# A change to a kernel

A Trainium2 kernel in raw Bass. Each change is traced through the code before it is run; then its result is given, and at the end why.

## The inputs

From the reference program:

~~~python
D_MODEL = 1024
BATCH = 1
SEQ = 512
DEPTH = 1
MLSTM_HEADS = 4
MLSTM_HEAD_DIM = D_MODEL // 8
MLSTM_WIDTH = MLSTM_HEADS * MLSTM_HEAD_DIM
HGRN_HEADS = 4
HGRN_HEAD_DIM = D_MODEL // 8
HGRN_WIDTH = HGRN_HEADS * HGRN_HEAD_DIM
MIX_WIDTH = MLSTM_WIDTH + HGRN_WIDTH
CONV_WIDTH = 4
MLSTM_CHUNK = 64
HGRN_CHUNK = 16
D_FF = ((8 * D_MODEL // 3 + 255) // 256) * 256
FFN_RESIDUAL_WEIGHT = 0.5
EPS = 1e-6
N_MOD = 9
M_NEG = -1e30
PROJ_SPLITS = [MLSTM_WIDTH, MLSTM_WIDTH, MLSTM_WIDTH, MLSTM_WIDTH, 2 * MLSTM_HEADS,
               HGRN_WIDTH, HGRN_WIDTH, HGRN_WIDTH, HGRN_WIDTH]
PROJ_WIDTH = sum(PROJ_SPLITS)
PROJ_IDX = list(np.cumsum(PROJ_SPLITS)[:-1])
DEPTH_2 = 2
GRID_W = 64
N_MIXERS = 2
NA_HEADS = 16
NA_HEAD_DIM = D_MODEL // NA_HEADS
NA_KH = 8
NA_KW = 16
DA_HEADS = 8
DA_HEAD_DIM = D_MODEL // (2 * DA_HEADS)
Q_BLOCK = 128
T5_BUCKETS = 32
T5_MAX_DIST = 128
D_FF_2 = 2816
CONV_WIDTH_2 = 3
PLE_DIM = 256
N_NORMS = 5
N_A_LAYERS = (DEPTH_2 + 1) // 2
def setup_inputs(seed=0):
    out = dict(first_inputs(seed))
    for name, value in second_inputs(seed + 1).items():
        if name != "x":
            out[name + "_2"] = value
    return out
def setup_inputs(seed=0):
    import zlib
    import numpy as np
    out = dict(_drawn_inputs(seed))
    spreads = {}
    factors = {'ffn1_pre_g': 4.535,
     'ffn1_post_g': 5.387,
     'mlstm_conv_b': 37.939,
     'hgrn_norm_g': 13.445,
     'ffn2_pre_g': 4.961,
     'ffn2_post_g': 6.058,
     't5_table_2': 8.0,
     'ffn_conv_b_2': 3.868,
     'mlstm_norm_g': 4.097,
     'da_subln_g_2': 7.377,
     'hgrn_lb_logits': 3.153}
    for name, (base, spread) in spreads.items():
        noise = np.random.default_rng([zlib.crc32(name.encode()), seed]).standard_normal(out[name].shape)
        drawn = base * np.exp(spread * noise) if base else spread * noise
        out[name] = __import__('jax').numpy.asarray(drawn.astype(out[name].dtype))
    for name, factor in factors.items():
        out[name] = (out[name] * factor).astype(out[name].dtype)
    return out
~~~

## The kernel

This version passes the check below. Parts that the changes do not touch are left out, as marked.

~~~python
from contextlib import ExitStack
import numpy as np
import concourse.bass as bass
from concourse import mybir
F32 = mybir.dt.float32
F32R = mybir.dt.float32r
U8 = mybir.dt.uint8
ALU = mybir.AluOpType
ACT = mybir.ActivationFunctionType
P = 128
D = 1024
S = 512
KT = D // P
F = 2816
FT = F // P
UC = 256
UNIT = KT * UC
J = F // UC
# ... lines 19 to 25 stand in the diff
BIG = 1e30
LAMBDA_INIT = 0.8 - 0.6 * float(np.exp(-0.3))
BIAS_ROW = 1024
LEVELS = 9
CHUNKS = ((0, 8), (8, 8), (16, 6))
VECS = (("c", 8), ("ada_b", 72), ("ffn1_pre", 8), ("ffn1_post", 8), ("mix_pre", 8), ("mix_post", 8),
        ("ffn2_pre", 8), ("ffn2_post", 8), ("conv_w", 32), ("conv_b", 8), ("mnorm", 4), ("hnorm", 4),
        ("lb", 8), ("norm_g", 80), ("subln", 1), ("fconv_w", 132), ("fconv_b", 44))
VOFF = {}
_at = 0
for _name, _n in VECS:
    VOFF[_name] = _at
    _at += _n
NVEC = _at
class Steps:
    def __init__(self, eng, sem):
        self.eng, self.sem, self.n, self.reg, self.k = eng, sem, 0, None, 0
    def step(self, ins):
        ins.then_inc(self.sem, 1)
        self.n += 1
    def wait(self):
        self.eng.wait_ge(self.sem, self.n if self.reg is None else self.reg * self.k + self.n)
    def do(self, ins):
        self.step(ins)
        self.wait()
# ... lines 51 to 56 left out
def build(nc, A, out):
    ctx = ExitStack()
    with ctx:
        def sb(name, shape, dt=F32, where=ctx):
            return where.enter_context(nc.sbuf_tensor(name, shape, dt))
        def sem(name):
            return ctx.enter_context(nc.semaphore(name))
# ... lines 64 to 69 stand in the diff
        wh = sb("wh", [P, 2, UNIT], F32R)
        wl = sb("wl", [P, 2, UNIT], F32R)
        A2 = sb("tmpA", [P, 2, S])
        B2 = sb("tmpB", [P, 2, S + 4])
        C2 = sb("tmpC", [P, 2, S])
        acc = sb("acc", [P, S])
        R = sb("rstd", [P, S])
        vec = sb("vec", [P, NVEC])
        small = sb("small", [64, 8])
# ... lines 79 to 84 stand in the diff
        coef = sb("coef", [P, 6, KT])
# ... lines 86 to 91 stand in the diff
        with ExitStack() as c:
# ... lines 93 to 102 stand in the diff
            mo = sb("mo", [P, NH, S], F32, c)
            hq = sb("hq", [P, NH, S], F32, c)
            hk = sb("hk", [P, NH, S], F32, c)
            hf = sb("hf", [P, NH, S], F32, c)
            hv = sb("hv", [P, TT, S], F32, c)
            hg = sb("hg", [P, NH, S], F32, c)
# ... lines 109 to 130 left out
        G = [ctx.enter_context(nc.psum_tensor(f"G{i}", [P, S], F32)) for i in range(4)]
        X = [ctx.enter_context(nc.psum_tensor(f"X{i}", [P, S], F32)) for i in range(4)]
        loaded = [sem("loaded0"), sem("loaded1")]
        ada_done = sem("ada_done")
        hi = sem("hi")
        lo = sem("lo")
# ... lines 137 to 156 stand in the diff
        gate_out = sem("gate_out")
        up_out = sem("up_out")
        hidh_ready = sem("hidh_ready")
# ... lines 160 to 174 left out
        wexp = sem("wexp")
        wdiag = sem("wdiag")
# ... lines 177 to 183 left out
        lv_m = sem("lv_m")
        lv_p = sem("lv_p")
        lv_c = sem("lv_c")
# ... lines 187 to 193 stand in the diff
        o_ready = sem("o_ready")
        att_s = sem("att_s")
        att_m = sem("att_m")
# ... lines 197 to 208 left out
        dve_sem = sem("dve_steps")
# ... lines 210 to 215 left out
        units = []
# ... lines 217 to 230 left out
        for layer in range(2):
# ... lines 232 to 248 left out
        def unit_dma(n):
            name, i = units[n]
            slot = raw[:, n % 2, :]
# ... lines 252 to 273 left out
        NORMS = ["pre", "post", "pre", "post", "pre", "post"] + ["pre", "post", "pre", "post", "pre"] * 2
        PRE = [NORMS[:e].count("pre") for e in range(len(NORMS))]
        POST = [NORMS[:e].count("post") for e in range(len(NORMS))]
        def pre_scale(e):
            if e < 6:
                i = PRE[e]
                return coef[:, i, :], mod[:, 24 * i:24 * i + 8]
            layer, w = divmod(e - 6, 5)
            at = VOFF["norm_g"] + (layer * 5 + w) * 8
            return vec[:, at:at + 8], None
# ... lines 284 to 301 left out
        def raw3(s):
            return raw[:, s, :].rearrange("p (k n) -> p k n", n=UC)
# ... lines 304 to 309 left out
        def head_bank(x):
            return G[2] if x < 2 * NH else G[x % 2]
        def OHI(x):
            return x + 1 if x < 2 * NH else x + 17
        rows_dram = nc.dram_tensor("t5_rows", (8, BIAS_ROW), F32, kind="Internal").ap()
        block = ctx.enter_context(nc.Block())
        @block.sync
        def _(sp):
# ... lines 318 to 334 stand in the diff
                dst, src = unit_dma(n)
                sp.dma_start(dst, src).then_inc(loaded[n % 2], 16)
            n = 0
            while n < NU:
# ... lines 339 to 349 stand in the diff
                    n += 1
            sp.wait_ge(h_ready, H_END)
            sp.dma_start(out.rearrange("(k p) t -> p k t", p=P), h[:, :, :]).then_inc(out_sem, 16)
            sp.wait_ge(out_sem, 16)
# ... lines 354 to 359 stand in the diff
                for k in range(KT):
# ... lines 361 to 386 stand in the diff
                if layer == 1:
                    pool.wait_ge(rows_out, 16)
                pool.wait_ge(done, DONE(UB[f"qkv{layer}"] - 1))
                for b in range(heads):
                    n = first + b
                    if b >= 2:
# ... lines 393 to 421 stand in the diff
            vecs, consts = A["vecs"], A["consts"]
            act.dma_start(vec[:, :], vecs).then_inc(consts_in, 16)
            act.dma_start(small[:, :], A["small"]).then_inc(consts_in, 16)
            act.dma_start(cst[:, :], consts).then_inc(consts_in, 16)
            act.dma_start(A2[:, :, :], A["levels"].rearrange("p (a s) -> p a s", a=2)).then_inc(consts_in, 16)
            act.dma_start(onehot[:, :], A["onehot"]).then_inc(consts_in, 16)
            act.dma_start(t5[:, :], A["t5_table_2"]).then_inc(consts_in, 16)
            act.dma_start(h[:, :, :], A["xT"].rearrange("(k p) t -> p k t", p=P)).then_inc(x_in, 16)
            act.wait_ge(consts_in, 96)
            nc.scalar.activation(silc[:, :], vec[:, VOFF["c"]:VOFF["c"] + KT], ACT.Silu).then_inc(setup_act, 1)
# ... lines 432 to 448 stand in the diff
                n = KT * e + k
# ... lines 450 to 463 stand in the diff
                for k in range(KT):
                    act.wait_ge(h_ready, h_base(e) + k + 1)
                    if next_squares:
                        square(e + 1, k, h[:, k, :])
            def product_out(e, q, n, yo):
                act.wait_ge(done, DONE(n))
                for i in range(2):
                    nc.scalar.activation(yo[:, 2 * q + i, :], G[2 * (q % 2) + i][:, :], ACT.Copy)\
                        .then_inc(yo_ready, 1)
                act.wait_ge(yo_ready, KT * POST[e] + 2 * q + 2)
                for i in range(2):
                    square(e, 2 * q + i, yo[:, 2 * q + i, :])
# ... lines 476 to 482 stand in the diff
                            if i == 0:
                                act.wait_ge(conv_ready, j * 2 + (FT * (f - 2) + 2))
                            x = nc.scalar.activation(B2[:, i, 1:S + 1], G[i][:, :], ACT.Copy)
                        else:
                            if i == 0:
# ... lines 488 to 494 stand in the diff
                            act.wait_ge(conv_ready, j * 2 + (FT * (f - 2) + i + 3))
                            b = vec[:, VOFF["fconv_b"] + FT * (f - 2):VOFF["fconv_b"] + FT * (f - 1)]
                            nc.scalar.activation(A2[:, i, :], C2[:, i, :], ACT.Gelu_apprx_tanh,
                                                 bias=b[:, bass.ds(j * 2 + i, 1)]).then_inc(sg_ready, 1)
                    act.wait_ge(up_out, j + (J * f + 2))
# ... lines 500 to 508 left out
            def product(name, e, yo):
                for i in range(4):
                    n = UB[name] + i
                    split_hi(n + 1, (n + 1) % 2)
                    product_out(e, i, n, yo)
# ... lines 514 to 521 stand in the diff
            def mix():
                u = UB["mix"]
                nconv = 0
                for i, (kind, half) in enumerate(MIX):
# ... lines 526 to 529 left out
                    act.wait_ge(done, DONE(n))
                    bank = G[2 * (i % 2):2 * (i % 2) + 2]
                    for t in range(2):
                        c = 2 * half + t
                        if kind in "qk":
                            if nconv + t >= 2:
                                act.wait_ge(mconv, nconv + t - 1)
                            nc.scalar.activation(B2[:, t, 3:S + 3], bank[t][:, :], ACT.Copy).then_inc(evac, 1)
                        elif kind in ("v", "hi"):
                            dst = (mv if kind == "v" else hv)[:, 2 * t:2 * t + 2, half * UC:(half + 1) * UC]
                            nc.scalar.activation(dst, bank[t][:, :].rearrange("p (a c) -> p a c", a=2),
                                                 ACT.Copy).then_inc(evac, 1)
# ... lines 542 to 544 left out
                        else:
                            dst, fn = {"hf": (hk, ACT.Sigmoid), "hq": (hq, ACT.Silu), "mo": (mo, ACT.Sigmoid),
                                       "hg": (hg, ACT.Silu)}[kind]
                            nc.scalar.activation(dst[:, c, :], bank[t][:, :], fn).then_inc(evac, 1)
                    if kind in "qk":
                        for t in range(2):
# ... lines 551 to 553 left out
                            nc.scalar.activation(mqk[:, tile, :], C2[:, t, :], ACT.Silu, bias=b).then_inc(msilu, 1)
# ... lines 555 to 558 left out
                nc.scalar.activation(C2[0:4, 1, :], C2[0:4, 1, :], ACT.Ln, bias=1.0).then_inc(row_l, 1)
                for t in range(NH):
                    act.wait_ge(fg_ready, t + 1)
                    nc.scalar.activation(hf[:, t, :], hf[:, t, :], ACT.Ln).then_inc(ln_ready, 1)
                for x in range(NH):
                    for j in range(TT):
# ... lines 565 to 569 left out
                        nc.scalar.activation(C2[:, n % 2, 0:w], B2[:, n % 2, 0:w], ACT.Exp, scale=-1.0)\
                            .then_inc(wexp, 1)
# ... lines 572 to 574 left out
                    nc.scalar.activation(B2[:, 1, 0:S], G[1][:, :], ACT.Abs).then_inc(em_ready, 1)
                    head_norm(x)
                    head_hi(x, x, x)
                for x in range(NH):
                    for i in range(1, LEVELS + 1):
# ... lines 580 to 587 left out
                        nc.scalar.activation(ex[:, :, 1, :], d[:, :, 1, :], ACT.Exp).then_inc(lv_e, 1)
                    head_norm(NH + x)
                    head_hi(NH + x, NH + x, NH + x)
            def qkv(layer):
                name = f"qkv{layer}"
                for i in range(12):
                    n = UB[name] + i
                    split_hi(n + 1, (n + 1) % 2)
                    act.wait_ge(done, DONE(n))
                    for t in range(2):
                        bank = G[2 * (i % 2) + t]
# ... lines 599 to 601 left out
                        elif i < 8:
                            nc.scalar.activation(ak[:, 2 * (i - 4) + t, :], bank[:, :], ACT.Copy).then_inc(evac, 1)
# ... lines 604 to 628 left out
            def na_hi(x):
                r = 64 * (x % 2)
                act.wait_ge(att_o, x + 1)
                nc.scalar.activation(yh[r:r + 64, x // 2, :], G[x % 2][r:r + 64, :], ACT.Copy).then_inc(o_hi, 1)
# ... lines 633 to 645 left out
            def ple(layer, e):
# ... lines 647 to 649 left out
                nc.scalar.activation(ph[:, :, :], p32[:, :, :], ACT.Copy).then_inc(ph_ready, 1)
                name = f"gate{layer}"
                for i in range(4):
                    n = UB[name] + i
                    split_hi(n + 1, (n + 1) % 2)
                    act.wait_ge(done, DONE(n))
# ... lines 656 to 658 left out
                if UB[f"proj{layer}"] + 1 < NU:
                    n = UB[f"proj{layer}"] + 1
                    split_hi(n, n % 2)
                    for k in range(KT):
                        act.wait_ge(h_ready, h_base(e) + k + 1)
                        square(e + 1, k, h[:, k, :])
# ... lines 665 to 675 stand in the diff
            post(3, True)
            pre(4)
            ffn(1, 5)
            post(5, True)
# ... lines 680 to 695 left out
        def _(dve):
# ... lines 697 to 703 left out
            nc.vector.tensor_tensor(lamc[0:64, 1:2], small[:, 2:3], small[:, 3:4], ALU.mult).then_inc(setup_dve, 1)
            dve.wait_ge(setup_act, 2)
            st.do(nc.vector.tensor_tensor(lbc[:, 1, :], lbv[:, 0:4], lbv[:, 4:8], ALU.add))
            st.do(nc.vector.reciprocal(lbc[:, 2, :], lbc[:, 1, :]))
            st.step(nc.vector.tensor_tensor(lbc[:, 0, :], lbv[:, 0:4], lbc[:, 2, :], ALU.mult))
            st.do(nc.vector.tensor_tensor(lbc[:, 1, :], lbv[:, 4:8], lbc[:, 2, :], ALU.mult))
            dve.wait_ge(setup_act, 3)
            st.do(nc.vector.tensor_tensor(lamc[:, 2:3], lamc[:, 1:2], lamc[:, 0:1], ALU.subtract))
# ... lines 712 to 742 stand in the diff
                        .then_inc(y_ready, 1)
# ... lines 744 to 756 stand in the diff
                    nc.vector.scalar_tensor_tensor(h[:, k, :], A2[:, k % 2, :], c[:, k:k + 1], h[:, k, :],
                                                   ALU.mult, ALU.add).then_inc(h_ready, 1)
            def ffn(f):
                u, conv, tb = UB[f"ffn{f}"], f >= 2, FT * f
                if conv:
                    dve.wait_ge(y_ready, KT * (PRE[E_PRE[f"ffn{f}"]] + 1))
# ... lines 763 to 769 left out
                with dve.Fori(0, J) as j:
                    st.enter(j, 4 if conv else 0)
                    split_lo(u + 1, (u + 1) % 2, j)
                    if conv:
                        dve.wait_ge(gate_out, j + (J * f + 2))
# ... lines 775 to 783 left out
                    dve.wait_ge(done, j * 2 + DONE(u + 1))
                    for i in range(2):
                        if conv:
                            dve.wait_ge(sg_ready, j * 2 + (FT * (f - 2) + i + 1))
                        elif i == 0:
                            dve.wait_ge(gate_out, j + (J * f + 2))
# ... lines 790 to 798 left out
                for s in range(12):
                    n = u + 2 * J + s + 1
                    split_lo(n, n % 2)
            def product(name):
                for i in range(4):
                    n = UB[name] + i + 1
# ... lines 805 to 813 stand in the diff
                else:
                    st.do(nc.vector.scalar_tensor_tensor(o, o, gain, R[:, :], ALU.mult, ALU.mult))
                    nc.vector.tensor_tensor(o, o, gate, ALU.mult).then_inc(ho2_ready, 1)
# ... lines 817 to 822 left out
            def mix():
                u, ev = UB["mix"], EV["mix"]
                dve.wait_ge(y_ready, KT * (PRE[2] + 1))
# ... lines 826 to 851 left out
                nc.vector.tensor_scalar(xf, xf, small[0:4, 5:6], None, ALU.add).then_inc(row_x, 1)
# ... lines 853 to 870 left out
                nc.vector.tensor_copy(uT[:, :], X[1][:, 0:TT * NH]).then_inc(uT_ready, 1)
                dve.wait_ge(uT_ready, 1)
                for x in range(NH):
                    for j in range(TT):
# ... lines 875 to 877 left out
                        if n >= 2:
                            dve.wait_ge(wexp, n - 1)
# ... lines 880 to 883 left out
                        dve.wait_ge(wdiag, n + 1)
# ... lines 885 to 897 left out
                for x in range(NH):
                    dve.wait_ge(ln_ready, x + 1)
                    if x:
                        dve.wait_ge(nd_mm, NH + x)
# ... lines 902 to 905 left out
                    def copy_level(i):
                        n = (LEVELS + 1) * x + i
                        dve.wait_ge(lv_p, n + 1)
                        bank = X[2 + n % 2]
# ... lines 910 to 944 left out
                    nc.vector.tensor_copy(A2[:, x % 2, :], G[0][:, :]).then_inc(ho_ready, 1)
                    g = vec[:, VOFF["hnorm"] + x:VOFF["hnorm"] + x + 1]
                    head_norm(NH + x, g, hg[:, x, :], NH + x)
            def bias(b):
                dve.wait_ge(flip_mm, b + 1)
                for i, w in ((0, 512), (1, NAB - 512)):
                    dst = nbias[:, b % 2, 512 * i:512 * i + w]
                    src = G[2 + i][:, 0:w]
                    if b < 16:
                        ins = nc.vector.tensor_tensor(
# ... lines 955 to 960 left out
            def add_bias(n, band, qt):
# ... lines 962 to 967 left out
                nc.vector.tensor_tensor_reduce(out=pb[:, s, :], in0=X[n % 2][:, :], in1=nbias[:, band % 2, c:c + S],
                                               scale=1.0, scalar=3.0e38, op0=ALU.add, op1=ALU.min,
# ... lines 970 to 994 left out
            def attend_da():
                dve.wait_ge(evac, EV["qkv1"] + 24)
                for step in range(32 + 5):
# ... lines 998 to 1005 left out
                    if 0 <= t < 32:
# ... lines 1007 to 1013 left out
                        nc.vector.scalar_tensor_tensor(pb[:, s, :], pb[:, s + 1, :], sm[:, 17 + s:18 + s],
                                                       pb[:, s, :], ALU.mult, ALU.add).then_inc(att_p, 1)
                    if step >= 8 and step % 4 == 0:
                        x = (step - 8) // 4
                        dve.wait_ge(att_o, 16 + x + 1)
                        nc.vector.tensor_copy(A2[:, x % 2, :], G[x % 2][:, :]).then_inc(ho_ready, 1)
# ... lines 1020 to 1024 left out
            def ple(layer, e):
# ... lines 1026 to 1034 left out
                for t in range(KT):
                    if t % 2 == 0:
                        dve.wait_ge(done, DONE(u) - 3 + t // 2)
                    nc.vector.tensor_tensor(A2[:, t % 2, :], G[t % 4][:, :], pgate[:, t, :], ALU.mult)\
                        .then_inc(pj, 1)
                    dve.wait_ge(pj, KT * layer + t + 1)
                    nc.vector.tensor_tensor(h[:, t, :], h[:, t, :], A2[:, t % 2, :], ALU.add).then_inc(h_ready, 1)
                if u + 1 < NU:
                    split_lo(u + 1, (u + 1) % 2)
# ... lines 1044 to 1049 stand in the diff
            product("mixo")
            post(3, yo_mix)
            pre(4)
            ffn(1)
            post(5, yo_ffn)
            e = 6
            for layer in range(2):
# ... lines 1057 to 1063 left out
                post(e + 1, yo_att)
                pre(e + 2)
                ffn(2 + layer)
                post(e + 3, yo_ffn)
                ple(layer, e + 4)
                e += 5
# ... lines 1070 to 1094 stand in the diff
                for i, (w, x) in enumerate(((slot_h, xh), (slot_l, xh), (slot_h, xl))):
                    a, b = (x, w) if swap else (w, x)
# ... lines 1097 to 1123 stand in the diff
                    q, (k0, kn) = s // 3, CHUNKS[s % 3]
                    weights_in(n)
                    if s % 3 == 0 and q >= 2:
                        pe.wait_ge(yo_ready, KT * POST[e + 1] + 2 * (q - 2) + 2)
# ... lines 1128 to 1132 left out
                    ins.then_inc(done, 1)
            def product(name, e, o_count):
                pe.wait_ge(o_ready, o_count)
                for i in range(4):
                    n = UB[name] + i
                    weights_in(n)
                    if i >= 2:
                        pe.wait_ge(yo_ready, KT * POST[e] + 2 * (i - 2) + 2)
                    unit_mm(n, n % 2, G[2 * (i % 2):2 * (i % 2) + 2]).then_inc(done, 1)
# ... lines 1142 to 1148 left out
            def head_stat(x):
                pe.wait_ge(hsq, x + 1)
                nc.tensor.matmul(head_bank(x)[:, :], onesH[:, :], C2[:, 0, :], start=True, stop=True)\
                    .then_inc(hmm, 1)
            def mix():
                ev = EV["mix"]
                for i, (kind, half) in enumerate(MIX):
# ... lines 1156 to 1168 left out
                    ins.then_inc(done, 1)
# ... lines 1170 to 1176 left out
                pe.wait_ge(msilu, 2 * NH)
                for x in range(NH):
# ... lines 1179 to 1181 left out
                    nc.tensor.matmul(X[1][:, :], sel, pair[0:4, 0, :], start=True, stop=True).then_inc(mb_mm, 1)
# ... lines 1183 to 1201 left out
                    pe.wait_ge(warg, TT * (x + 1))
                    nc.tensor.matmul(X[1][:, :], sel, pair[0:4, 1, :], start=True, stop=True).then_inc(mt_mm, 1)
                    head_stat(x)
                for x in range(NH):
                    pe.wait_ge(fg_ready, x + 1)
                    for i in range(LEVELS + 1):
                        n = (LEVELS + 1) * x + i
                        bank = X[2 + n % 2]
# ... lines 1210 to 1243 left out
            def qkv(layer, e):
                ev = EV[f"qkv{layer}"]
                for i in range(12):
# ... lines 1247 to 1255 left out
                    ins.then_inc(done, 1)
# ... lines 1257 to 1316 left out
            def ple(layer, e):
                stat(e)
                ev = EV[f"gate{layer}"]
                for i in range(4):
# ... lines 1321 to 1324 left out
                    unit_mm(n, n % 2, G[2 * (i % 2):2 * (i % 2) + 2], KT * PRE[e] if i == 0 else None)\
                        .then_inc(done, 1)
# ... lines 1327 to 1330 left out
                for t in range(KT):
                    if t >= 4:
                        pe.wait_ge(pj, KT * layer + t - 3)
                    for k in range(2):
                        c = slice(k * D + t * P, k * D + (t + 1) * P)
                        ins = passes(G[t % 4][:, :], wh[:, n % 2, c], wl[:, n % 2, c], ph[:, k, :], pl[:, k, :],
                                     k == 0, k == 1)
# ... lines 1338 to 1343 stand in the diff
            mix()
            product("mixo", 3, 8)
# ... lines 1346 to 1380 left out
def _constants():
# ... lines 1382 to 1384 left out
    col, key = np.arange(P)[:, None] % 64, np.arange(64)[None, :]
# ... lines 1386 to 1432 left out
~~~

## The check

Each version is built for the chip and then run in the instruction-level simulator with its race detector on. The run must end, and the outputs must be finite and agree with the reference within bounds. A version can fail by a data race, a semaphore race, a deadlock, NaN or inf, wrong values, a read of memory that it has not written, or a refusal by the build. The simulator fills memory that was never written with NaN and refuses most reads of bytes that still belong to an earlier tile. The race detector takes semaphore waits and drains, with what follows from them, as order. Queue order serves between TensorE's matmuls and transposes, except in the row-tile case below; on another engine it does not order a compute instruction's write after an earlier compute instruction's read, whatever the distance. It also counts as data races, when nothing orders them, two engines on one PSUM bank and 32-partition quadrant, reads included; two matmuls from different row tiles of one tiling mode into one bank and quadrant; and two Pool instructions in which different Q7 cores both read or both write the same 16 partitions, the cores being counted from each operand's start partition. A wait on an engine's compute instruction covers its earlier compute instructions. Most reads of SBUF or PSUM bytes last written under another tensor's name are refused, padding included.

## Change 1, to the kernel above

~~~diff
--- before.py
+++ after.py
@@ -19,7 +19,10 @@
 TT = S // P
 NH = 4
 N_MOD = 9
-ADA_PAIRS = N_MOD * D // UC // 2
+ADA_UNITS = N_MOD * D // UC
+ADA_UP = ADA_UNITS - 2 * (F // UC)
+ADA_A = 3
+ADA_FIRST = 8
 EPS = 1e-6
 DH = 128
 NAB = 14 * 64
@@ -64,6 +67,10 @@
         h = sb("h", [P, KT, S])
         with ExitStack() as c:
             yo_ffn = sb("yo_ffn", [P, KT, S], F32, c)
+        with ExitStack() as c:
+            ada_a = sb("ada_a", [P, ADA_A, UNIT], F32, c)
+            onehot = sb("onehot", [32, BIAS_ROW], F32, c)
+            t5rows = sb("t5rows", [8, BIAS_ROW], F32, c)
         yh = sb("yh", [P, KT, S], F32R)
         yl = sb("yl", [P, KT, S], F32R)
         raw = sb("raw", [P, 2, UNIT])
@@ -79,6 +86,7 @@
         cst = sb("cst", [P, 320])
         lev = sb("lev", [P, 8, P], U8)
         ones = sb("ones", [P, P])
+        eps = sb("eps", [P, 1])
         onesD = sb("onesD", [P, P])
         onesH = sb("onesH", [P, P])
         mod = sb("mod", [P, N_MOD * KT])
@@ -86,6 +94,8 @@
         lbc = sb("lbc", [P, 3, NH])
         sm = sb("sm", [P, 32])
         lamc = sb("lamc", [P, 4])
+        t5 = sb("t5", [32, 8])
+        silc = sb("silc", [P, KT])
         ident = cst[:, 0:P]
         flip = cst[:, P:2 * P]
         namask = cst[:, 2 * P:2 * P + 64]
@@ -93,10 +103,7 @@
             hidh = sb("hidh", [P, FT, S], F32R, c)
             hidl = sb("hidl", [P, FT, S], F32R, c)
         with ExitStack() as c:
-            onehot = sb("onehot", [32, BIAS_ROW], F32, c)
-            t5 = sb("t5", [32, 8], F32, c)
-            t5rows = sb("t5rows", [8, BIAS_ROW], F32, c)
-            silc = sb("silc", [P, KT], F32, c)
+            ada_b = sb("ada_b", [P, ADA_UP - ADA_A, UNIT], F32, c)
         with ExitStack() as c:
             mqk = sb("mqk", [P, 2 * NH, S], F32, c)
             mv = sb("mv", [P, TT, S], F32, c)
@@ -137,20 +144,20 @@
         done = sem("done")
         consts_in = sem("consts_in")
         x_in = sem("x_in")
+        ada_in = [sem(f"ada_in{i}") for i in range(ADA_UP)]
         fcols_in = sem("fcols_in")
         memset_done = sem("memset_done")
         setup_act = sem("setup_act")
         setup_dve = sem("setup_dve")
         setup_pe = sem("setup_pe")
+        coef_ready = sem("coef_ready")
         rows_out = sem("rows_out")
         sq_ready = sem("sq_ready")
         sq_acc = sem("sq_acc")
         stat_mm = sem("stat_mm")
-        var_ready = sem("var_ready")
         rstd_ready = sem("rstd_ready")
         h_ready = sem("h_ready")
         t_ready = sem("t_ready")
-        y32_ready = sem("y32_ready")
         yh_ready = sem("yh_ready")
         y_ready = sem("y_ready")
         yo_ready = sem("yo_ready")
@@ -187,7 +194,6 @@
         ho_ready = sem("ho_ready")
         hsq = sem("hsq")
         hmm = sem("hmm")
-        hvar = sem("hvar")
         hrs = sem("hrs")
         ho2_ready = sem("ho2_ready")
         o_hi = sem("o_hi")
@@ -318,17 +324,19 @@
             ada = A["ada_w"][0].rearrange("(k p) n -> p k n", p=P)
             def slot(s):
                 return raw[:, s, :].rearrange("p (k n) -> p k n", n=UC)
-            for s in range(2):
-                sp.dma_start(slot(s), ada[:, :, s * UC:(s + 1) * UC]).then_inc(loaded[s], 16)
-            with sp.Fori(1, ADA_PAIRS) as i:
-                for s in range(2):
-                    sp.wait_ge(ada_done, i * 2 + (s - 1))
-                    sp.dma_start(slot(s), ada[:, :, bass.ds(i * (2 * UC) + s * UC, UC)]).then_inc(loaded[s], 16)
+            for i in range(ADA_UP):
+                place = ada_a[:, i, :] if i < ADA_A else ada_b[:, i - ADA_A, :]
+                sp.dma_start(place.rearrange("p (k n) -> p k n", n=UC), ada[:, :, i * UC:(i + 1) * UC])\
+                    .then_inc(ada_in[i], 16)
+            def load_ada(j, s):
+                sp.wait_ge(lo, j * 2 + (s + 1))
+                sp.dma_start(slot(s), ada[:, :, bass.ds(j * (2 * UC) + (ADA_UP + s) * UC, UC)])\
+                    .then_inc(loaded[s], 16)
             def load(n):
-                if n < 2:
-                    sp.wait_ge(ada_done, 2 * ADA_PAIRS - 1 + n)
-                else:
+                if n >= 2:
                     sp.wait_ge(lo, n - 1)
+                if units[n] in (("ffn0", 2 * J), ("ffn0", 2 * J + 1)):
+                    sp.wait_ge(ada_done, ADA_UNITS - 1 + n % 2)
                 if units[n] == ("mix", GATE_UNIT):
                     sp.dma_start(slot(n % 2)[:, :, 32:36], cols(W["w_in"], MIX_COL["if"] + 4, 4))\
                         .then_inc(fcols_in, 16)
@@ -339,11 +347,20 @@
                 name, i = units[n]
                 if name.startswith("ffn") and i == 2:
                     f, u = int(name[3:]), UB[name]
+                    if f == 0:
+                        for s in range(2):
+                            load_ada(0, s)
                     with sp.Fori(1, J) as j:
                         for s in range(2):
-                            sp.wait_ge(lo, j * 2 + (u + s - 1))
+                            if f == 0:
+                                sp.wait_ge(ada_done, j * 2 + (ADA_UP + s - 1))
+                            else:
+                                sp.wait_ge(lo, j * 2 + (u + s - 1))
                             src = (GATE, UP)[s][f](j * UC)
                             sp.dma_start(slot((u + s) % 2), src).then_inc(loaded[(u + s) % 2], 16)
+                        if f == 0:
+                            for s in range(2):
+                                load_ada(j, s)
                     n += 2 * J - 2
                 else:
                     load(n)
@@ -354,6 +371,7 @@
         @block.gpsimd
         def _(pool):
             nc.gpsimd.memset(ones[:, :], 1.0).then_inc(memset_done, 1)
+            nc.gpsimd.memset(eps[:, :], EPS).then_inc(memset_done, 1)
             nc.gpsimd.memset(onesD[:, :], 1.0 / D).then_inc(memset_done, 1)
             nc.gpsimd.memset(onesH[:, :], 1.0 / DH).then_inc(memset_done, 1)
             def add_squares(e):
@@ -361,26 +379,13 @@
                     n = KT * e + k
                     pool.wait_ge(sq_ready, n + 1)
                     if k == 0:
-                        if e:
-                            pool.wait_ge(stat_mm, e)
+                        if POST[e]:
+                            pool.wait_ge(stat_mm, POST[e])
                         nc.gpsimd.tensor_copy(acc[:, :], C2[:, n % 2, :]).then_inc(sq_acc, 1)
                     else:
                         pool.wait_ge(sq_acc, n)
                         nc.gpsimd.tensor_tensor(acc[:, :], acc[:, :], C2[:, n % 2, :], ALU.add)\
                             .then_inc(sq_acc, 1)
-            def scale_shift(e):
-                scale, bias = pre_scale(e)
-                for k in range(KT):
-                    n = KT * PRE[e] + k
-                    pool.wait_ge(t_ready, n + 1)
-                    if n >= 2:
-                        pool.wait_ge(y_ready, n - 1)
-                    if bias is None:
-                        nc.gpsimd.tensor_scalar(B2[:, k % 2, 0:S], A2[:, k % 2, :], scale[:, k:k + 1], None,
-                                                ALU.mult).then_inc(y32_ready, 1)
-                    else:
-                        nc.gpsimd.tensor_scalar(B2[:, k % 2, 0:S], A2[:, k % 2, :], scale[:, k:k + 1],
-                                                bias[:, k:k + 1], ALU.mult, ALU.add).then_inc(y32_ready, 1)
             def bands(layer):
                 heads, first = (16, 0) if layer == 0 else (8, 16)
                 table = A["rpb_band"] if layer == 0 else rows_dram
@@ -393,29 +398,17 @@
                         pool.wait_ge(flip_mm, n - 1)
                     src = bass.AP(table.tensor, table.offset + b * BIAS_ROW, [[1, P], [1, NAB]])
                     pool.dma_start(hank[:, n % 2, :], src).then_inc(hank_in[n % 2], 16)
-            e = 0
-            for name in ("ffn0", "mix", "ffn1"):
-                add_squares(e)
-                scale_shift(e)
-                if name == "mix":
-                    for n in range(NH * TT):
-                        pool.wait_ge(wexp, n + 1)
-                        w = C2[:, n % 2, 0:P]
-                        nc.gpsimd.affine_select(out=w, in_=w, compare_op=ALU.is_ge, fill=0.0, base=0,
-                                                pattern=[[1, P]], channel_multiplier=-1).then_inc(wdiag, 1)
-                add_squares(e + 1)
-                e += 2
-            for layer in range(2):
-                add_squares(e)
-                scale_shift(e)
-                bands(layer)
-                add_squares(e + 1)
-                add_squares(e + 2)
-                scale_shift(e + 2)
-                add_squares(e + 3)
-                add_squares(e + 4)
-                scale_shift(e + 4)
-                e += 5
+            for e, norm in enumerate(NORMS):
+                if norm == "post":
+                    if e == 3:
+                        for n in range(NH * TT):
+                            pool.wait_ge(wexp, n + 1)
+                            w = C2[:, n % 2, 0:P]
+                            nc.gpsimd.affine_select(out=w, in_=w, compare_op=ALU.is_ge, fill=0.0, base=0,
+                                                    pattern=[[1, P]], channel_multiplier=-1).then_inc(wdiag, 1)
+                    if e in (7, 12):
+                        bands((e - 7) // 5)
+                    add_squares(e)
         @block.scalar
         def _(act):
             st = Steps(act, act_sem)
@@ -432,17 +425,20 @@
             nc.scalar.activation(lev[:, :, :].rearrange("p (a l) s -> p a (l s)", a=2), A2[:, :, :], ACT.Copy)
             act.wait_ge(setup_pe, 2)
             for i in range(2):
-                st.step(nc.scalar.activation(t5rows[:, i * S:(i + 1) * S], X[1 + i][0:8, :], ACT.Copy))
+                st.step(nc.scalar.activation(t5rows[:, i * S:(i + 1) * S], X[2 + i][0:8, :], ACT.Copy))
             st.wait()
             act.dma_start(rows_dram, t5rows[:, :]).then_inc(rows_out, 16)
             act.wait_ge(setup_dve, 1)
             lbv = vec[:, VOFF["lb"]:VOFF["lb"] + 8]
             nc.scalar.activation(lbv, lbv, ACT.Exp).then_inc(setup_act, 1)
             act.wait_ge(setup_pe, 3)
-            nc.scalar.activation(lamc[:, 0:2], X[3][:, 0:2], ACT.Exp).then_inc(setup_act, 1)
+            nc.scalar.activation(lamc[:, 0:2], G[3][:, 0:2], ACT.Exp).then_inc(setup_act, 1)
             act.wait_ge(rows_out, 16)
-            def split_hi(n, slot, jj=0):
-                act.wait_ge(loaded[slot], jj * 16 + 16 * (ADA_PAIRS + n // 2 + 1))
+            def split_hi(n, slot, jj=0, ahead=False):
+                if ahead:
+                    act.wait_ge(loaded[slot], jj * 32 + 16 * (2 * (n // 2) + 1))
+                else:
+                    act.wait_ge(loaded[slot], jj * 16 + 16 * (J + n // 2 + 1))
                 act.wait_ge(done, jj * 2 + DONE(n - 2))
                 nc.scalar.activation(wh[:, slot, :], raw[:, slot, :], ACT.Copy).then_inc(hi, 1)
             def square(e, k, src):
@@ -450,14 +446,26 @@
                 if n >= 2:
                     act.wait_ge(sq_acc, n - 1)
                 nc.scalar.activation(C2[:, n % 2, :], src, ACT.Square).then_inc(sq_ready, 1)
+            def rsqrt(bank):
+                st.do(nc.scalar.activation(R[:, :], bank[:, :], ACT.Ln, bias=eps[:, 0:1]))
+                return nc.scalar.activation(R[:, :], R[:, :], ACT.Exp, scale=-0.5)
             def root(e):
-                act.wait_ge(var_ready, e + 1)
-                nc.scalar.activation(R[:, :], R[:, :], ACT.Sqrt).then_inc(rstd_ready, 1)
+                if NORMS[e] == "pre":
+                    act.wait_ge(sq_acc, KT * (e + 1))
+                else:
+                    act.wait_ge(stat_mm, POST[e] + 1)
+                rsqrt(X[0]).then_inc(rstd_ready, 1)
             def pre(e):
+                scale, bias = pre_scale(e)
                 root(e)
                 for k in range(KT):
                     n = KT * PRE[e] + k
-                    act.wait_ge(y32_ready, n + 1)
+                    act.wait_ge(t_ready, n + 1)
+                    if n >= 2:
+                        act.wait_ge(y_ready, n - 1)
+                    b = 0.0 if bias is None else bias[:, k:k + 1]
+                    st.do(nc.scalar.activation(B2[:, k % 2, 0:S], A2[:, k % 2, :], ACT.Identity,
+                                               scale=scale[:, k:k + 1], bias=b))
                     nc.scalar.activation(yh[:, k, :], B2[:, k % 2, 0:S], ACT.Copy).then_inc(yh_ready, 1)
             def post(e, next_squares):
                 root(e)
@@ -476,7 +484,7 @@
             def ffn(f, e):
                 u, conv, tb = UB[f"ffn{f}"], f >= 2, FT * f
                 with act.Fori(0, J) as j:
-                    split_hi(u + 1, (u + 1) % 2, j)
+                    split_hi(u + 1, (u + 1) % 2, j, f == 0)
                     act.wait_ge(done, j * 2 + DONE(u))
                     for i in range(2):
                         if conv:
@@ -488,7 +496,7 @@
                                 act.wait_ge(hid_ready, j * 2 + (tb + 1))
                             x = nc.scalar.activation(A2[:, i, :], G[i][:, :], ACT.Silu)
                     x.then_inc(gate_out, 1)
-                    split_hi(u + 2, u % 2, j)
+                    split_hi(u + 2, u % 2, j, f == 0)
                     if conv:
                         act.wait_ge(hid_ready, j * 2 + (tb + 1))
                         for i in range(2):
@@ -514,8 +522,8 @@
             def head_norm(x):
                 act.wait_ge(ho_ready, x + 1)
                 nc.scalar.activation(C2[:, 0, :], A2[:, x % 2, :], ACT.Square).then_inc(hsq, 1)
-                act.wait_ge(hvar, x + 1)
-                nc.scalar.activation(R[:, :], R[:, :], ACT.Sqrt).then_inc(hrs, 1)
+                act.wait_ge(hmm, x + 1)
+                rsqrt(head_bank(x)).then_inc(hrs, 1)
             def head_hi(x, tile, count):
                 act.wait_ge(ho2_ready, x + 1)
                 nc.scalar.activation(yh[:, tile, :], A2[:, x % 2, :], ACT.Copy).then_inc(o_hi, 1)
@@ -665,11 +673,13 @@
             act.wait_ge(x_in, 16)
             for k in range(KT):
                 square(0, k, h[:, k, :])
-            act.wait_ge(loaded[0], 16 * (ADA_PAIRS + 1))
+            act.wait_ge(loaded[0], 16)
             nc.scalar.activation(wh[:, 0, :], raw[:, 0, :], ACT.Copy).then_inc(hi, 1)
+            act.wait_ge(coef_ready, 1)
             pre(0)
             ffn(0, 1)
             post(1, True)
+            act.wait_ge(coef_ready, 3)
             pre(2)
             mix()
             product("mixo", 3, yo_mix)
@@ -712,31 +722,28 @@
             st.do(nc.vector.tensor_scalar(lamc[:, 2:3], lamc[:, 2:3], -LAMBDA_INIT, None, ALU.add))
             st.do(nc.vector.tensor_scalar(lamc[:, 3:4], vec[:, VOFF["subln"]:VOFF["subln"] + 1],
                                           1.0 - LAMBDA_INIT, None, ALU.mult))
-            dve.wait_ge(ada_done, 2 * ADA_PAIRS)
             ab = vec[:, VOFF["ada_b"]:VOFF["ada_b"] + 72]
-            st.do(nc.vector.tensor_tensor(mod[:, :], G[0][:, 0:72], ab, ALU.add))
             for i, first in enumerate((gate_out, up_out, hid_ready)):
                 nc.vector.memset(sm[:, 24 + i:25 + i], 0.0).then_inc(first, 1)
-            pre_g = ("ffn1_pre", "mix_pre", "ffn2_pre")
-            post_g = ("ffn1_post", "mix_post", "ffn2_post")
-            for i in range(3):
-                g = vec[:, VOFF[pre_g[i]]:VOFF[pre_g[i]] + 8]
-                st.step(nc.vector.scalar_tensor_tensor(coef[:, i, :], mod[:, 24 * i + 8:24 * i + 16], 1.0, g,
-                                                       ALU.add, ALU.mult))
-                g = vec[:, VOFF[post_g[i]]:VOFF[post_g[i]] + 8]
-                st.do(nc.vector.scalar_tensor_tensor(coef[:, 3 + i, :], mod[:, 24 * i + 16:24 * i + 24],
-                                                     (0.5, 1.0, 0.5)[i], g, ALU.mult, ALU.mult))
+            def modulation(first, last):
+                st.do(nc.vector.tensor_tensor(mod[:, first:last], X[1][:, first:last], ab[:, first:last], ALU.add))
+            def pre_coef(i):
+                g = VOFF[("ffn1_pre", "mix_pre", "ffn2_pre")[i]]
+                return nc.vector.scalar_tensor_tensor(coef[:, i, :], mod[:, 24 * i + 8:24 * i + 16], 1.0,
+                                                      vec[:, g:g + 8], ALU.add, ALU.mult)
+            def post_coef(i):
+                g = VOFF[("ffn1_post", "mix_post", "ffn2_post")[i]]
+                return nc.vector.scalar_tensor_tensor(coef[:, 3 + i, :], mod[:, 24 * i + 16:24 * i + 24],
+                                                      (0.5, 1.0, 0.5)[i], vec[:, g:g + 8], ALU.mult, ALU.mult)
+            dve.wait_ge(ada_done, ADA_FIRST)
+            modulation(0, 2 * ADA_FIRST)
+            pre_coef(0).then_inc(coef_ready, 1)
             def split_lo(n, slot, jj=0):
                 dve.wait_ge(hi, jj * 2 + n + 1)
                 nc.vector.tensor_tensor(wl[:, slot, :], raw[:, slot, :], f32(wh[:, slot, :]), ALU.subtract)\
                     .then_inc(lo, 1)
-            def variance(e):
-                dve.wait_ge(stat_mm, e + 1)
-                st.do(nc.vector.tensor_scalar(R[:, :], X[0][:, :], EPS, None, ALU.add))
-                nc.vector.reciprocal(R[:, :], R[:, :]).then_inc(var_ready, 1)
+            def pre(e):
                 dve.wait_ge(rstd_ready, e + 1)
-            def pre(e):
-                variance(e)
                 def low(k):
                     dve.wait_ge(yh_ready, KT * PRE[e] + k + 1)
                     nc.vector.tensor_tensor(yl[:, k, :], B2[:, k % 2, 0:S], f32(yh[:, k, :]), ALU.subtract)\
@@ -744,13 +751,13 @@
                 for k in range(KT):
                     n = KT * PRE[e] + k
                     if n >= 2:
-                        dve.wait_ge(y32_ready, n - 1)
+                        dve.wait_ge(yh_ready, n - 1)
                     nc.vector.tensor_tensor(A2[:, k % 2, :], h[:, k, :], R[:, :], ALU.mult).then_inc(t_ready, 1)
                     if k:
                         low(k - 1)
                 low(KT - 1)
             def post(e, yo):
-                variance(e)
+                dve.wait_ge(rstd_ready, e + 1)
                 c = post_scale(e)
                 for k in range(KT):
                     st.do(nc.vector.tensor_tensor(A2[:, k % 2, :], yo[:, k, :], R[:, :], ALU.mult))
@@ -805,9 +812,6 @@
                     split_lo(n, n % 2)
             def head_norm(x, gain, gate, tile):
                 o = A2[:, x % 2, :]
-                dve.wait_ge(hmm, x + 1)
-                st.do(nc.vector.tensor_scalar(R[:, :], head_bank(x)[:, :], EPS, None, ALU.add))
-                nc.vector.reciprocal(R[:, :], R[:, :]).then_inc(hvar, 1)
                 dve.wait_ge(hrs, x + 1)
                 if gate is None:
                     nc.vector.scalar_tensor_tensor(o, o, gain, R[:, :], ALU.mult, ALU.mult).then_inc(ho2_ready, 1)
@@ -1044,6 +1048,12 @@
             split_lo(0, 0)
             pre(0)
             ffn(0)
+            dve.wait_ge(ada_done, ADA_UNITS)
+            modulation(2 * ADA_FIRST, N_MOD * KT)
+            for i in range(3):
+                st.do(post_coef(i))
+            for i in (1, 2):
+                pre_coef(i).then_inc(coef_ready, 1)
             post(1, yo_ffn)
             pre(2)
             mix()
@@ -1070,25 +1080,27 @@
         @block.tensor
         def _(pe):
             pe.wait_ge(consts_in, 96)
-            pe.wait_ge(memset_done, 3)
+            pe.wait_ge(memset_done, 4)
             pe.wait_ge(setup_act, 1)
-            with pe.Fori(0, ADA_PAIRS) as i:
-                for s in range(2):
-                    pe.wait_ge(loaded[s], i * 16 + 16)
-                    for t in range(2):
-                        for k in range(KT):
-                            x = nc.tensor.matmul(G[0][:, bass.ds(i * 4 + (2 * s + t), 1)],
-                                                 raw3(s)[:, k, t * P:(t + 1) * P], silc[:, k:k + 1],
-                                                 start=k == 0, stop=k == KT - 1)
-                    x.then_inc(ada_done, 1)
+            def modulate(w, col):
+                for t in range(2):
+                    for k in range(KT):
+                        x = nc.tensor.matmul(X[1][:, bass.ds(col + t, 1)], w[:, k * UC + t * P:k * UC + (t + 1) * P],
+                                             silc[:, k:k + 1], start=k == 0, stop=k == KT - 1)
+                x.then_inc(ada_done, 1)
             for i in range(2):
-                nc.tensor.matmul(X[1 + i][0:8, :], t5[:, :], onehot[:, i * S:(i + 1) * S], start=True, stop=True)\
+                nc.tensor.matmul(X[2 + i][0:8, :], t5[:, :], onehot[:, i * S:(i + 1) * S], start=True, stop=True)\
                     .then_inc(setup_pe, 1)
             pe.wait_ge(setup_dve, 2)
-            nc.tensor.matmul(X[3][:, 0:2], ones[0:64, :], lamc[0:64, 0:2], start=True, stop=True)\
+            nc.tensor.matmul(G[3][:, 0:2], ones[0:64, :], lamc[0:64, 0:2], start=True, stop=True)\
                 .then_inc(setup_pe, 1)
             pe.wait_ge(setup_act, 3)
-            nc.tensor.matmul(X[3][:, 0:2], ones[0:64, :], ones[0:64, 0:2], start=True, stop=True).then_inc(done, 1)
+            def modulate_ahead(first, last):
+                for i in range(first, last):
+                    pe.wait_ge(ada_in[i], 16)
+                    modulate(ada_a[:, i, :] if i < ADA_A else ada_b[:, i - ADA_A, :], 2 * i)
+            modulate_ahead(0, ADA_FIRST)
+            nc.tensor.matmul(G[3][:, 0:2], ones[0:64, :], ones[0:64, 0:2], start=True, stop=True).then_inc(done, 1)
             def weights_in(n, jj=0):
                 pe.wait_ge(lo, jj * 2 + n + 1)
             def passes(bank, slot_h, slot_l, xh, xl, first, last, swap=False):
@@ -1097,27 +1109,38 @@
                     ins = nc.tensor.matmul(bank, a, b, start=first and i == 0, stop=last and i == 2)
                 return ins
             def stat(e):
-                pe.wait_ge(sq_acc, KT * (e + 1))
-                nc.tensor.matmul(X[0][:, :], onesD[:, :], acc[:, :], start=True, stop=True).then_inc(stat_mm, 1)
+                if NORMS[e] == "post":
+                    pe.wait_ge(sq_acc, KT * (e + 1))
+                    nc.tensor.matmul(X[0][:, :], onesD[:, :], acc[:, :], start=True, stop=True)\
+                        .then_inc(stat_mm, 1)
+                    return
+                for k in range(KT):
+                    n = KT * e + k
+                    pe.wait_ge(sq_ready, n + 1)
+                    nc.tensor.matmul(X[0][:, :], onesD[:, :], C2[:, n % 2, :], start=k == 0, stop=k == KT - 1)\
+                        .then_inc(sq_acc, 1)
             def unit_mm(n, slot, banks, y_wait=None):
-                for t in range(2):
-                    for k in range(KT):
-                        if y_wait is not None and t == 0:
-                            pe.wait_ge(y_ready, y_wait + k + 1)
+                for k in range(KT):
+                    if y_wait is not None:
+                        pe.wait_ge(y_ready, y_wait + k + 1)
+                    for t in range(2):
                         c = slice(t * P, (t + 1) * P)
                         ins = passes(banks[t][:, :], wh3(slot)[:, k, c], wl3(slot)[:, k, c], yh[:, k, :],
                                      yl[:, k, :], k == 0, k == KT - 1)
                 return ins
             def ffn(f, e):
                 u = UB[f"ffn{f}"]
-                pe.wait_ge(y_ready, KT * (PRE[e] + 1))
                 with pe.Fori(0, J) as j:
                     weights_in(u, j)
                     pe.wait_ge(gate_out, j + (J * f + 1))
-                    unit_mm(0, u % 2, G[0:2]).then_inc(done, 1)
+                    unit_mm(0, u % 2, G[0:2], KT * PRE[e]).then_inc(done, 1)
                     weights_in(u + 1, j)
                     pe.wait_ge(up_out, j + (J * f + 1))
                     unit_mm(0, (u + 1) % 2, G[2:4]).then_inc(done, 1)
+                    if f == 0:
+                        for s in range(2):
+                            pe.wait_ge(loaded[s], j * 32 + 32)
+                            modulate(raw[:, s, :], j * 4 + 2 * (ADA_UP + s))
                 pe.wait_ge(hid_ready, FT * (f + 1) + 1)
                 for s in range(12):
                     n = u + 2 * J + s
@@ -1338,6 +1361,7 @@
                     if t % 2:
                         ins.then_inc(done, 1)
             stat(0)
+            modulate_ahead(ADA_FIRST, ADA_UP)
             ffn(0, 0)
             stat(1)
             stat(2)
~~~

### Trace

1. Hunks in order.
- Constants: ADA_UNITS = 9·1024/256 = 36, J = 11, ADA_UP = 14, ADA_A = 3, ADA_FIRST = 8.
- `ada_a` [P,3,2048], `onehot`, `t5rows` get a scope after `yo_ffn`, before `yh`, `yl`, `raw`.
- New `eps`; `t5`, `silc` become persistent; `ada_b` [P,11,2048] takes the scope after `hidh`/`hidl`.
- Semaphores: `ada_in[0..13]`, `coef_ready` added; `var_ready`, `y32_ready`, `hvar` removed.
- SP: 14 ada units loaded ahead; 22 more through `raw` inside the ffn0 loop.
- Pool: `eps` memset; `add_squares` for post norms only; `scale_shift` removed.
- ACT: setup reads X[2], X[3], G[3]; `split_hi(ahead)`; `rsqrt` by Ln and Exp; scale and shift in `pre`; `coef_ready` waits.
- DVE: `modulation` from X[1] in two parts; `variance` removed.
- PE: `modulate` into X[1]; pre `stat` accumulates C2 into X[0]; `unit_mm` k-outer.

2. Where does `ada_a` lie? `yo_ffn` takes 8·512·4 = 16384 bytes and its scope is closed. The new scope starts at the same offset: `ada_a` 24576, `onehot` 4096, `t5rows` 4096, total 32768. It closes too, so `yh` and `yl` (16384 each) start there. `ada_a[:,0:2]` shares bytes with `yh`; `ada_a[:,2]`, `onehot`, `t5rows` share with `yl`. PE reads `ada_a` in `modulate_ahead(0, 8)`. ACT writes `yh` after `coef_ready` ≥ 1, which follows `dve.wait_ge(ada_done, ADA_FIRST)`. DVE writes `yl` later still. `onehot` is read by PE matmuls before those; `t5rows` is drained at `act.wait_ge(rows_out, 16)`, ahead of `yh_ready`. Every read precedes the overwrite.

3. `ada_b` is 11·8192 = 90112 bytes, equal to `hidh` + `hidl` = 2·22·2048, so no growth. PE reads it last in `modulate_ahead(8, 14)`, before `ffn(0,0)`. The printed ACT and DVE trips wait on `done` at DONE(u) and DONE(u+1), incremented by later matmuls. The `hidh`/`hidl` writes themselves are left out.

4. `loaded` counts, u = 0. Per slot the order is weight j, ada j. Weight j completes at 32j+16, ada j at 32j+32. `split_hi(1,1,j,True)` waits 32j+16: 16, 176 at j=5, 336 at j=10. `split_hi(2,0,j,True)` waits 32j+48: weight j+1; at j=10 it is 368, unit 22, the 23rd load on slot 0. After the loop, n=23 waits 16·(11+11+1) = 368, the 23rd load on slot 1. PE waits 32j+32. Counts agree.

5. Can two loads on one slot be in flight, or a count pass a waiter? `load_ada(j,s)` waits `lo` ≥ 2j+s+1, the split of unit 2j+s, which follows `hi` and ACT's `loaded` wait. The next weight waits `ada_done` ≥ 2j+13+s; the modulate of ada (j−1,s) brings it to 14+2(j−1)+s+1 = 2j+13+s. For j=1: 15, 16; j=10: 33, 34. Units 22, 23 wait 35 and 36, the values after (10,0) and (10,1). Each DMA is issued after the previous waiter on that slot passed, and `raw` reads are complete first.

6. Cycle in the loop? PE trip j: gate 2j, up 2j+1, modulates. Weight 2j+2 needs only those modulates. ACT issues `gate_out`, then blocks in `split_hi(u+2)` for weight 2j+2. The modulates need ada (j,1), hence `lo` of 2j+1, which DVE gives at the top of trip j. PE's up matmul needs `up_out` ≥ j+1, from the initial memset or trip j−1. Nothing needed lies behind ACT's block. At setup, PE waits `setup_act` 3, whose Exp needs `setup_pe` 3, already given. No cycle.

7. X[1] columns. Ahead: 0..27. Loop: 4j+28+2s+t, from 28 to 71. All 72 are written before `modulation(16,72)`, which waits `ada_done` ≥ 36. Each group's `start` clears bank bits but not data, as the Trainium skill, PSUM — Partial Sum Buffer, states; finished columns keep their values. `pre_coef(0)` uses `mod[8:16]`, and the bias `mod[0:8]`, both in the first part.

8. Bank conflict on X[1]? DVE reads `X[1][:, 0:16]` after `ada_done` ≥ 8. PE writes columns 16..27 of the same bank in `modulate_ahead(8,14)`, right after `stat(0)`. The same page warns that disjoint columns of one bank and quadrant collide. What orders the two? `stat(0)` waits only on `sq_ready`. ACT issues `square(0,k)` after `x_in` and `sq_acc`; its `act.wait_ge(coef_ready, 1)` comes after all eight squares and the `wh` copy. `modulate_ahead` waits only `ada_in[i]`, from SP DMAs that wait for nothing. PE's earlier setup waits on DVE and ACT end with `setup_dve` 2 and `setup_act` 3, both incremented before `modulation`. In the other direction DVE waits `ada_done` ≥ 8, which covers units 0..7 only. Neither the DVE read nor the PE writes of units 8..13 is ordered before the other. This is a PSUM conflict between two engines, on all four quadrants.

9. Is it reached? Before it: t5 matmuls into X[2], X[3], read by ACT after `setup_pe` 2. G[3] is read by ACT, then `setup_act` 3, then the dummy matmul. `eps` is covered by `memset_done` 4 on PE, carried to ACT by `sq_acc`. Those close, so the run arrives at step 8.

10. Pre statistics. `square` waits `sq_acc` ≥ n−1, the matmul that read C2 slot n%2; `sq_acc` counts 8 per norm from PE or Pool in turn. `root(0)` waits 8. Pool's `stat_mm` ≥ POST[e] matches post-only increments: e=3 waits 1; `root(3)` waits 2. X[0] rewrite follows ACT's Ln through later `sq_ready`. Consistent.

11. ACT `pre`. B2 slot k%2 is rewritten after `y_ready` ≥ n−1, DVE's low(n−2), itself behind `yh_ready`. A2 slot rewrite waits `yh_ready` ≥ n−1. R is written after DVE's reads through `h_ready` or `y_ready` and PE. Identity with pointer scale and bias is legal on ACT. exp(−0.5·ln(v+eps)) is the same function; the exp table error is about 2e-5 relative.

12. `unit_mm` k-outer alternates two banks, each group with its own `start`. The later X[1] read, after `ada_done` 36, follows all writes; the next printed writer of X[1] is in `mix`, behind `y_ready`. `coef_ready` 3 covers coef 1 and 2. In `head_norm` ACT reads the bank after `hmm`, with DVE off it.

13. Weighing. Counts, aliasing and progress close. One fault stands on printed lines: DVE's read of X[1] in `modulation(0,16)` against PE's writes in `modulate_ahead(ADA_FIRST, ADA_UP)`. The ordering is missing on every schedule and it lies early, before ffn0. The forecast is a data race report on bank X[1].

Verdict before the run: it fails with a data race (chance of passing: 6 in 100).

### Result

The version failed with a data race.

~~~text
PsumBankConflict: PSUM bank conflict (core 0): PE WRITE(X1) and the earlier DVE READ(X1) both use PSUM bank 5, partitions 0-31, and nothing orders them: the earlier instruction is DVE instruction #16 and engine PE is only synchronized with DVE instructions through #5.
Prior Instruction I-3242 : DVE TensorTensor wait:S[ada_done]>=8 out=[dt.float32@mod_set:[[72, 128], [1, 16]]] in=[dt.float32@X1_set:[[512, 128], [1, 16]], dt.float32@vec_set+8:[[441, 128], [1, 16]]] op=AluOpType.add  update:S[dve_steps]++1
Current Instruction I-6255 :  PE Matmult wait:S[ada_in8]>=16 out=[dt.float32@X1_set+16:[[512, 128], [1, 1]]] in=[dt.float32@silc_set:[[8, 128], [1, 1]], dt.float32@ada_b_set+10240:[[22528, 128], [1, 128]]] start_tensor_calc=True stop_tensor_calc=False tile_size=(128, 128) tile_position=(0, 0) 
~~~

## Trying a fix

Step 8 found this: DVE's read of `X1`, under `ada_done` >= 8, against PE's `ada_in8` matmul at column 16 in bank 5. PE is synchronized with DVE only through #5; the read is #16. PE must wait for `coef_ready` 1, which follows that read.

~~~diff
--- before.py
+++ after.py
@@ -1362,4 +1362,5 @@
                         ins.then_inc(done, 1)
             stat(0)
+            pe.wait_ge(coef_ready, 1)
             modulate_ahead(ADA_FIRST, ADA_UP)
             ffn(0, 0)
~~~

`pre_coef(0)` is issued after `modulation(0, 2 * ADA_FIRST)` has been waited for, so its increment covers the read. DVE needs only `ada_done` 8 and setup for it, all given before PE waits, so no cycle arises. Increments 2 and 3 of `coef_ready` need `ada_done` 36, behind the new wait. The second read follows all writes. The remaining risk is a later fault, in the left-out mix or attention lines, that this stop hid. Chance of passing: 80 in 100.

The patched version passed the check.

The run confirms that one wait on `coef_ready` 1 removes the report and that the check finds no later fault; the patched version was not run on a chip. This cures the fault. It gives up the overlap of units 8..13 with DVE's first `modulation` and `pre_coef(0)`; `stat(0)` stays ahead of the wait. Putting the second batch's columns in a bank of their own would also mend it, if one is free.

## Why change 1 failed

The rule comes from the Trainium skill, PSUM — Partial Sum Buffer: two engines on one bank and quadrant must be ordered, even on disjoint columns. Before the change DVE read the modulation products, then in `G[0]`, once, after `dve.wait_ge(ada_done, 2 * ADA_PAIRS)`, when every modulation product was written.

A chip would be harmed too whenever the two overlap: that page reports a collision error and wrong data for the reader (not run on a chip).

The trace in hindsight. Step 8 decided it, with the missing order in both directions. Step 3 rested on left-out lines for the `hidh`/`hidl` writes, and step 12 on printed writers of X[1] alone. The patched version passes with one added wait, so in the simulator the aliasing of steps 2 and 3, the counts and progress of steps 4 to 6 and the accuracy of the Ln and Exp root in step 11 hold. The trace named no second fault, and the run showed none.

To carry over. When a change reads part of a PSUM bank early while TensorE still fills other columns of it, look for a wait on PE that follows the reader's completion before the next matmul into that bank on a quadrant that the reader touches. Disjoint columns in one bank and quadrant do not separate two engines.
